# A change to a kernel

A Trainium2 kernel in raw Bass. Each change is traced through the code before it is run; then its result is given, and at the end why.

## The inputs

From the reference program:

~~~python
D_MODEL = 1024
BATCH = 1
SEQ = 1024
DEPTH = 1
D_MIX = D_MODEL
N_BRANCH = 3
LRU_HEADS = 4
LRU_BLOCK = D_MIX // LRU_HEADS
LRU_CONV_WIDTH = 4
LRU_C = 8.0
HGRN_HEADS = 8
HGRN_DK = D_MIX // HGRN_HEADS
HGRN_DV = D_MIX // HGRN_HEADS
HGRN_CHUNK = 64
GATE_CLIP = 30.0
CONF_WIDTH = 31
MEM_LEN = 256
XA_HEADS = 4
XA_HEAD_DIM = D_MODEL // XA_HEADS
D_FF = 4 * D_MODEL
EPS = 1e-6
IN_SPLIT_SIZES = (D_MIX, D_MIX,
                  D_MIX, D_MIX, D_MIX, D_MIX,
                  D_MIX, D_MIX,
                  N_BRANCH * D_MODEL)
N_IN = sum(IN_SPLIT_SIZES)
kernel_name = "hybrid_rglru_hgrn2_conformer_block"
~~~

The reference program's inputs, by name, type and shape:

~~~text
x: float32 [1, 1024, 1024]
mem: float32 [1, 256, 1024]
hgrn_lower_bounds: float32 [1, 1024]
norm_pre_mix: float32 [1, 1024]
norm_post_mix: float32 [1, 1024]
w_in: float32 [1, 1024, 11264]
lru_conv_w: float32 [1, 4, 1024]
lru_conv_b: float32 [1, 1024]
lru_wx: float32 [1, 4, 256, 256]
lru_bx: float32 [1, 1024]
lru_wa: float32 [1, 4, 256, 256]
lru_ba: float32 [1, 1024]
lru_lambda: float32 [1, 1024]
hgrn_norm_g: float32 [1, 128]
conf_dw_w: float32 [1, 31, 1024]
conf_dw_b: float32 [1, 1024]
conf_ln_g: float32 [1, 1024]
conf_ln_b: float32 [1, 1024]
w_branch: float32 [1, 3, 1024, 1024]
w_mix_out: float32 [1, 1024, 1024]
norm_pre_xa: float32 [1, 1024]
norm_post_xa: float32 [1, 1024]
mem_norm_g: float32 [1, 1024]
xa_wq: float32 [1, 1024, 1024]
xa_wkv: float32 [1, 1024, 2048]
xa_wo: float32 [1, 1024, 1024]
norm_pre_mlp: float32 [1, 1024]
norm_post_mlp: float32 [1, 1024]
mlp_w1: float32 [1, 1024, 4096]
mlp_w2: float32 [1, 4096, 1024]
~~~

## The kernel

This version passes the check below. Parts that the changes do not touch are left out, as marked.

~~~python
from contextlib import ExitStack
import concourse.bass as bass
from concourse import mybir
F32 = mybir.dt.float32
F32R = mybir.dt.float32r
U8 = mybir.dt.uint8
ACT = mybir.ActivationFunctionType
ALU = mybir.AluOpType
AX_X = mybir.AxisListType.X
P = 128
D = 1024
T = 1024
M = 256
KB = D // P
HALF = T // 2
CHUNK = 128
NCH = T // CHUNK
LEVELS = 7
CW, LW = 31, 4
# ... lines 20 to 24 left out
XA_HEADS = 4
XA_SCALE = float(D // XA_HEADS) ** -0.5
MT = M // P
ST = HALF // P
(G_PRE_MIX, G_POST_MIX, G_PRE_XA, G_POST_XA, G_PRE_MLP, G_POST_MLP, G_MEM, HLB, LRU_B, LRU_BX,
 LRU_BA, LRU_LAM, HG_G, CONF_B, CONF_G, CONF_LB) = range(16)
LRU_W = 16
CONF_W = LRU_W + LW
NP = CONF_W + CW
# ... lines 34 to 40 left out
N_BR = N_GATE + 3 * KB
N_MIX = N_BR + 2 * 3 * KB
N_Q = N_MIX + 2 * KB
N_WO = N_Q + 2 * KB
# ... lines 45 to 58 left out
        self.eng, self.sem, self.base, self.k = eng, sem, 0, 0
    def at(self, ins):
        ins.then_inc(self.sem, 1)
        self.k += 1
        return self.base + self.k
    def wait(self, value):
        self.eng.wait_ge(self.sem, value)
    def loop(self, per, start=0):
        self.per, self.start, self.before = per, start, self.base + self.k
# ... lines 68 to 78 left out
def build(nc, xT, memT, wall, lru_gates, params, masks, ident_in, out):
    with ExitStack() as ctx:
        def sem(name):
            return ctx.enter_context(nc.semaphore(name))
        def sems(name, n=2):
            return [sem(f"{name}{i}") for i in range(n)]
        origin = -(-nc.sbuf_base // 64) * 64
        def at(name, offset, shape, dt=F32):
            return nc.alloc_sbuf_tensor_at(name, shape, dt, offset=origin + offset)
        ROW = T * 4
        HROW = HALF * 4
        ident = at("ident", 0, [P, P])
        ones = at("ones", 512, [P, P])
        lvmask = at("lvmask", 1024, [P, LEVELS, CHUNK // 2], U8)
        par = at("par", 1472, [P, KB, NP])
        der = at("der", 1472 + 4 * KB * NP, [P, 16, KB])
        small = at("small", 1472 + 4 * KB * NP + 512, [P, 16])
        WGT = 1472 + 4 * KB * NP + 512 + 64
# ... lines 97 to 100 left out
        KV_SLOT = (0, 2, 1, 3)
        M0 = N_CONF // 2
        HT = WGT + 6 * ROW
# ... lines 104 to 106 left out
        CONV = HT + 16 * ROW
        PAD = CW - 1
        UB = (T + PAD + 2) * 4
# ... lines 110 to 115 left out
        ARENA = CONV + 2 * UB + 7 * ROW
# ... lines 117 to 122 left out
        xx = [at(f"xx{h}", CONV + h * 4 * ROW, [P, KB, HALF]) for h in range(2)]
        sqm = at("sqm", ARENA - ROW, [P, 2, HALF])
# ... lines 125 to 157 left out
        for i, name in enumerate(names):
            hg[name] = at(f"hg_{name}", ARENA + i * ROW, [P, T])
        hqp = [at(f"hg_qp{i}", ARENA + 7 * ROW + i * HROW, [P, HALF]) for i in range(2)]
        hg["qs"] = at("hg_qs", CONV, [P, T])
        hg["nw"] = at("hg_nw", CONV + 2 * UB + 6 * ROW, [P, T])
        assert ROW <= UB
        hg["oc"] = at("hg_oc", CONV + 2 * UB + ROW, [P, T])
        hg["rt"] = at("hg_rt", CONV + 2 * UB + 2 * ROW, [P, T])
# ... lines 166 to 173 stand in the diff
        hx_hi = [at(f"hx_hi{h}", HT + h * 8 * ROW, [P, KB, HALF], F32R) for h in range(2)]
        hx_lo = [at(f"hx_lo{h}", HT + h * 8 * ROW + 4 * ROW, [P, KB, HALF], F32R) for h in range(2)]
        kh, kl = (at(f"k_{s}", HT + 2 * i * ROW, [P, KB, M], F32R) for i, s in enumerate(("hi", "lo")))
        vh, vl = (at(f"v_{s}", HT + (4 + 2 * i) * ROW, [P, MT, D], F32R) for i, s in enumerate(("hi", "lo")))
        prob = [at(f"prob{i}", HT + (8 + i) * ROW, [P, ST, M]) for i in range(2)]
        pt_hi = at("pt_hi", HT + 10 * ROW, [P, MT, HALF], F32R)
        pt_lo = at("pt_lo", HT + 11 * ROW, [P, MT, HALF], F32R)
        ps = [ctx.enter_context(nc.psum_tensor(f"ps{u}", [P, T], F32)) for u in range(2)]
# ... lines 182 to 187 stand in the diff
        stat = [xa[:, h * HALF:(h + 1) * HALF] for h in range(2)]
        def half_bank(u, r):
            return ps[u][:, r * HALF:(r + 1) * HALF]
        def dram(name, shape, dt=F32):
            return nc.dram_tensor(name, shape, dt, kind="Internal").ap()
# ... lines 193 to 198 left out
        x_d = dram("x_d", [D, T])
        branch_d = (lru_d, hgrn_d, conv_d)
        def half_pair(d, t, h):
            return d[bass.ds(t, 2), :, h * HALF:(h + 1) * HALF].rearrange("t p n -> p t n")
        def rows_pair(d, j, h):
            return d[2 * j * P:(2 * j + 2) * P, h * HALF:(h + 1) * HALF].rearrange("(t p) n -> p t n", p=P)
# ... lines 205 to 216 left out
        mm_done = sem("mm_done")
        evac = sems("evac")
# ... lines 219 to 225 left out
        h_normed, h_hi_done, h_split = sem("h_normed"), sem("h_hi_done"), sem("h_split")
        conv_done, conv_stored, glu_stored, glu_loaded = sem("conv_done"), sem("conv_stored"), sem("glu_stored"), sems("glu_loaded")
        lg_loaded, lg_split, xc_ready, xc_hi_done, lru_split = (sem(s) for s in ("lg_loaded", "lg_split", "xc_ready", "xc_hi_done", "lru_split"))
        lmm_done, lgate_done, la_ready, ldec_done, lm_ready, lmult_done, ylru_ready = (
            sem(s) for s in ("lmm_done", "lgate_done", "la_ready", "ldec_done", "lm_ready", "lmult_done", "ylru_ready"))
        ylru_stored = sem("ylru_stored")
        hsig, hsigq, hsigg, diag_done, lv_ready, lv_done, lv_free = (
            sem(s) for s in ("hsig", "hsigq", "hsigg", "diag_done", "lv_ready", "lv_done", "lv_free"))
        vtr_done, vtok_done, kr_ready, ktr_done, krt_done, ds_done, state_ready = (
            sem(s) for s in ("vtr_done", "vtok_done", "kr_ready", "ktr_done", "krt_done", "ds_done", "state_ready"))
        out_done, osq_done, oc_done, hstat_done, hrt_done, hy_ready, hy_stored, hy_free = (
            sem(s) for s in ("out_done", "osq_done", "oc_done", "hstat_done", "hrt_done", "hy_ready", "hy_stored", "hy_free"))
        gate_stored = sems("gate_stored")
        csum_ready, cmean_mm, cmean_ready, cdev_ready, cdev_sq, cvar_ready, cvar_mm, cstd_ready = (
            sem(s) for s in ("csum_ready", "cmean_mm", "cmean_ready", "cdev_ready", "cdev_sq",
                             "cvar_ready", "cvar_mm", "cstd_ready"))
        cdev_loaded, y_loaded = sems("cdev_loaded", KB // 2), sems("y_loaded")
# ... lines 243 to 257 stand in the diff
        def _(pe):
            def mm3(out, wh, wl, xh, xl, start, stop):
                nc.tensor.matmul(out, wh, xh, start=start, stop=False)
# ... lines 261 to 265 left out
            def product(u, out, hi, lo, cols=slice(None)):
                for k in range(KB):
                    mm = mm3(out, w_hi[:, u, k], w_lo[:, u, k], hi[:, k, cols], lo[:, k, cols], k == 0, k == KB - 1)
                return mm
            def half_of(u, n):
                cols = slice(n * HALF, (n + 1) * HALF)
                return product(u, ps[u][:, cols], h_hi, h_lo, cols)
            def full_tile(m, u):
# ... lines 274 to 281 stand in the diff
            def half_tiles(m0, hi, lo):
                with pe.Fori(m0 // 2, m0 // 2 + 2) as i:
                    for r in range(2):
                        half_pair(2 * i + r, r, hi, lo)
            def keys_tile(n):
# ... lines 287 to 294 left out
                mm.then_inc(mm_done, 1)
            def values_tile(n):
                slot, group, pair = KV_SLOT[n % 4], (n - KB) // 4, n % 4
# ... lines 298 to 313 left out
            for n in range(2):
                cols = slice(n * HALF, (n + 1) * HALF)
# ... lines 316 to 323 left out
            with pe.Fori(0, KB // 2) as b:
# ... lines 325 to 331 left out
                for p in range(2):
                    for g, acc in enumerate((xa, xb)):
                        if p:
                            pe.wait_ge(lgate_done, 4 * b + g + 1)
                        for n in range(2):
                            cols = slice(n * HALF, (n + 1) * HALF)
# ... lines 338 to 375 left out
            def head_stat(h):
                pe.wait_ge(osq_done, h)
                for n in range(2):
                    cols = slice(n * HALF, (n + 1) * HALF)
# ... lines 380 to 425 left out
            def all_tokens_sum(acc, ready, count, done):
                pe.wait_ge(ready, count)
                for n in range(2):
                    cols = slice(n * HALF, (n + 1) * HALF)
                    mm = nc.tensor.matmul(xa[:, cols], ones[:], acc[:, cols], start=True, stop=True)
                mm.then_inc(done, 1)
            for i in range(6):
                pe.wait_ge(y_split, 4 * (i + 1))
                if i > 1:
                    half_tiles((N_BR + KB * i) // 2, yb_hi[i % 2], yb_lo[i % 2])
                    continue
                for j in range(4):
                    half_pair(N_BR // 2 + 4 * i + j, j % 2, yb_hi[i], yb_lo[i])
                    if i == 0 and j == 0:
# ... lines 440 to 467 stand in the diff
                    if c >= 2:
                        pe.wait_ge(exp_done, c - 1)
                    bank = xb[:, (c % 2) * HALF:(c % 2) * HALF + M]
                    rows = slice(st * P, (st + 1) * P)
# ... lines 472 to 475 left out
            def probs_turn(h, hd):
                i = h * XA_HEADS + hd
                pe.wait_ge(p_ready, ST * (i + 1))
# ... lines 479 to 498 left out
            for h in range(2):
                for u in range(2):
                    pe.wait_ge(evac[u], (N_Q + KB * (h + 1)) // 2)
                scores(h, 0)
                for hd in range(XA_HEADS):
                    if hd + 1 < XA_HEADS:
                        scores(h, hd + 1)
                    probs_turn(h, hd)
                    values(h, hd)
            pe.wait_ge(o_split, 8)
            half_pair(N_WO // 2, 0, yb_hi[0], yb_lo[0])
# ... lines 510 to 535 stand in the diff
            s = Steps(dve, dve_step)
            def done(ins):
                s.wait(s.at(ins))
            def low(out, full, hi):
                return v.tensor_tensor(out, full, hi.bitcast(F32), ALU.subtract)
            def scaled(out, x, gain, r):
                return v.scalar_tensor_tensor(out, x, gain, r, ALU.mult, ALU.mult)
# ... lines 543 to 545 left out
            def add(out, a, b):
                return v.tensor_tensor(out, a, b, ALU.add)
            def mul(out, a, b):
                return v.tensor_tensor(out, a, b, ALU.mult)
            def sub(out, a, b):
                return v.tensor_tensor(out, a, b, ALU.subtract)
            def affine(out, x, a, b):
                return v.tensor_scalar(out, x, a, b, ALU.mult, ALU.add)
            def neg_gain(gain, c):
                return der[:, NEG + NEG_GAINS.index(gain), bass.ds(c, 1)]
# ... lines 556 to 608 left out
            def square_sums(k):
                dve.wait_ge(xsq_done, k + 1)
                if k == 0:
                    ins = v.tensor_copy(x_acc[:], xsq[:, 0])
                else:
                    dve.wait_ge(xacc_done, k)
                    ins = add(x_acc[:], x_acc[:], xsq[:, k % 2])
# ... lines 616 to 624 left out
            def values_low(group, mt):
                i = MT * group + mt
                dve.wait_ge(kv_hi_done, KB + i + 1)
                cols = slice(group * HALF, (group + 1) * HALF)
# ... lines 629 to 782 left out
            def head(h):
# ... lines 784 to 816 left out
                for l in range(2, LEVELS):
                    last = widen(h, l)
# ... lines 819 to 837 left out
            def centred(p):
                idx, j = divmod(p, 4)
                h = BR_ORDER[idx][1]
                cols = slice(h * HALF, (h + 1) * HALF)
# ... lines 842 to 851 left out
            for i in range(KB // 2):
                dve.wait_ge(glu_loaded[i % 2], 16 * (i // 2) + 16)
                cout_free(i + KB // 2, True)
                last = conv_taps(ub[1 - i % 2], 2 * i + 1, range(CW), s.base + s.k)
# ... lines 856 to 876 left out
            for q in range(24):
# ... lines 878 to 886 left out
                for u in range(2):
                    dve.wait_ge(mm_done, 2 * m + u + 1)
                    out_ = slot[:, u] if br else macc[h][:, 2 * j + u]
                    mul(out_, half_bank(u, q % 2), slot[:, u]).then_inc(evac[u], 1)
                if br:
                    if br == 2:
                        dve.wait_ge(g_used, sums_to(4 * BR_ORDER.index((1, h)) + j))
                    for u in range(2):
                        dve.wait_ge(evac[u], m + 1)
                        t = 2 * j + u
                        add(macc[h][:, t], macc[h][:, t], slot[:, u]).then_inc(g_used, 1)
# ... lines 898 to 903 left out
                if q and BR_ORDER[(q - 1) // 4][0] == 2:
                    mixed_low(q - 1)
                if q == 7:
# ... lines 907 to 996 stand in the diff
                c = ST * i + st
# ... lines 998 to 1004 stand in the diff
                dve.wait_ge(exp_done, c + 1)
                done(v.reciprocal(total, total))
                v.tensor_scalar(prob[i % 2][:, st], prob[i % 2][:, st], total, None, ALU.mult).then_inc(p_ready, 1)
            def softmax(i):
                softmax_stat(i, 0)
                for st in range(1, ST):
# ... lines 1011 to 1013 left out
            for h in range(2):
                softmax(h * XA_HEADS)
                for hd in range(XA_HEADS):
                    i = h * XA_HEADS + hd
                    if hd + 1 < XA_HEADS:
                        softmax(i + 1)
                    dve.wait_ge(pt_hi_done, i + 1)
                    low(pt_lo[:], xa[:].rearrange("p (m n) -> p m n", m=MT), pt_hi[:]).then_inc(pt_split, 1)
                    for dt in range(2):
# ... lines 1023 to 1042 stand in the diff
            def down_out(m, h, j, r):
                for u in range(2):
                    t = bass.ds(2 * j + u, 1)
                    dve.wait_ge(mm_done, 2 * m + u + 1)
                    add(xx[h][:, t], xx[h][:, t], half_bank(u, r)).then_inc(evac[u], 1)
            for h in range(2):
# ... lines 1049 to 1060 stand in the diff
                            for r in range(2):
                                down_out(m0 + 2 * i + r, h, 2 * i + r, r)
                    elif b:
                        wait_sum(m0)
                        for j in range(KB // 2):
# ... lines 1066 to 1081 stand in the diff
            s = Steps(act, act_step)
            def done(ins):
                s.wait(s.at(ins))
            def copy(out, x, scale=1.0):
                return a.activation(out, x, ACT.Copy, scale=scale)
            def rsqrt(y, t, x, scale):
                done(a.activation(y, x, ACT.Abs_reciprocal_sqrt, bias=eps, scale=scale))
                return a.activation(t, y, ACT.Square, scale=(scale / 2) ** 0.5)
            for i in range(2):
                act.wait_ge(mem_in[i], 16)
                a.activation(mem_sq[:, 4 * i:4 * i + 4], mem[:, 4 * i:4 * i + 4], ACT.Square).then_inc(mem_sq_done, 1)
# ... lines 1093 to 1104 left out
            def values_high(group):
                act.wait_ge(mem_normed, 1)
                act.wait_ge(mm_done, KB + 4 * (group + 1))
                for mt in range(MT):
                    cols = slice(group * HALF, (group + 1) * HALF)
# ... lines 1110 to 1160 left out
            def state_keys(h):
                act.wait_ge(ktr_done, h)
                last = (NCH - 1) * CHUNK
# ... lines 1164 to 1201 left out
            def branch_high(p):
                idx, j = divmod(p, 4)
                y = yst[p % 2]
                if BR_ORDER[idx][0] == 2:
                    for u in range(2):
                        act.wait_ge(y_pre, KB * BR_ORDER[idx][1] + 2 * j + u + 1)
                        c = 2 * j + u
                        last = s.at(a.activation(y[:, u], y[:, u], ACT.Silu, bias=pc(c, CONF_LB), scale=pc(c, CONF_G)))
# ... lines 1210 to 1231 left out
            for q in range(24):
# ... lines 1233 to 1237 left out
                if q == 0:
                    act.wait_ge(cmean_mm, 1)
                    copy(cmu[:], xa[:], 1.0 / D).then_inc(cmean_ready, 1)
                if 0 < q < 5:
                    for u, buf in enumerate((cout, gbuf)):
# ... lines 1243 to 1248 left out
                        a.activation(buf[:], cdev[:, t], ACT.Square).then_inc(cdev_sq, 1)
                if q and BR_ORDER[(q - 1) // 4][0] == 2:
                    mixed_high(q - 1)
                if q == 7:
# ... lines 1253 to 1324 stand in the diff
                if i >= 2:
                    act.wait_ge(tr_done, i - 1)
                for st in range(ST):
                    c = ST * i + st
# ... lines 1329 to 1336 stand in the diff
                for hd in range(XA_HEADS):
                    i = h * XA_HEADS + hd
                    if hd + 1 < XA_HEADS:
                        exponentials(i + 1)
                    act.wait_ge(tr_done, i + 1)
                    if i:
                        act.wait_ge(pv_done, 2 * i)
                    copy(pt_hi[:], xa[:].rearrange("p (m n) -> p m n", m=MT)).then_inc(pt_hi_done, 1)
# ... lines 1345 to 1376 stand in the diff
                            for r in range(2):
                                j = 2 * i + r
                                for u in range(2):
# ... lines 1380 to 1391 stand in the diff
            pool.wait_ge(w_high, 1)
            for i in runs(pool, (N_END - N_CONF) // 2):
                m = M0 + i
                for u in range(2):
                    pool.wait_ge(w_loaded[u], 16 * i + 16)
                    pool.wait_ge(mm_done, 2 * m + u - 1 if not first(i) else 2 * m + 2 * u - 2)
                    nc.gpsimd.tensor_tensor(small[:, 13:14], small[:, 12:13], small[:, 12:13], ALU.add)
                    nc.gpsimd.tensor_scalar(w_hi[:, u], w_raw[:, u], 1.0, 1.0, ALU.mult, ALU.mult).then_inc(w_high, 1)
                    pool.wait_ge(w_high, 2 * i + u + 2)
                    nc.gpsimd.tensor_tensor(w_lo[:, u], w_raw[:, u], w_hi[:, u].bitcast(F32), ALU.subtract).then_inc(w_split, 1)
# ... lines 1402 to 1563 left out
    lx, ly, hq, hf, hi, hgate, ca, cg = (win[i] for i in range(8))
# ... lines 1565 to 1577 left out
    for kind, b in MLP_ORDER:
        block = slice(b * D, (b + 1) * D)
        wall.append(tiles(w1[:, block] if kind == "up" else w2[block]))
# ... lines 1581 to 1605 left out
~~~

## The check

Each version is built for the chip and then run in the instruction-level simulator with its race detector on. The run must end, and the outputs must be finite and agree with the reference within bounds. A version can fail by a data race, a semaphore race, a deadlock, NaN or inf, wrong values, a read of memory that it has not written, or a refusal by the build. The simulator fills memory that was never written with NaN and refuses most reads of bytes that still belong to an earlier tile.

## Change 1, to the kernel above

~~~diff
--- before.py
+++ after.py
@@ -166,8 +166,11 @@
         yb_hi = [at(f"yb_hi{s}", ARENA + s * 8 * ROW, [P, KB, HALF], F32R) for s in range(2)]
         yb_lo = [at(f"yb_lo{s}", ARENA + s * 8 * ROW + 4 * ROW, [P, KB, HALF], F32R) for s in range(2)]
         yst = [at(f"yst{i}", ARENA + (16 + i) * ROW, [P, 2, HALF]) for i in range(2)]
-        xs = at("xs", ARENA + 16 * ROW, [P, 2, HALF])
-        nt = at("nt", ARENA + 17 * ROW, [P, 2, HALF])
+        nt = [at(f"nt{i}", ARENA + (17 - i) * ROW, [P, 2, HALF]) for i in range(2)]
+        xs_mix = at("xs_mix", ARENA + 8 * ROW, [P, 4, 2, HALF])
+        xs_xa = at("xs_xa", HT + 12 * ROW, [P, 4, 2, HALF])
+        xs_end = at("xs_end", HT, [P, 4, 2, HALF])
+        xs_of = (xs_mix, xs_mix, xs_xa, xs_xa, xs_xa, xs_end)
         nacc = [at(f"nacc{h}", ARENA + 18 * ROW + h * HROW, [P, HALF]) for h in range(2)]
         rn = [at(f"rn{h}", ARENA + 19 * ROW + h * HROW, [P, HALF]) for h in range(2)]
         assert origin + ARENA + 20 * ROW <= nc.sbuf_usable_end, (origin + ARENA + 20 * ROW, nc.sbuf_usable_end)
@@ -182,6 +185,7 @@
         xa = ctx.enter_context(nc.psum_tensor("xa", [P, T], F32))
         xb = ctx.enter_context(nc.psum_tensor("xb", [P, T], F32))
         cacc = [xa, xb]
+        sums = [xb[:, h * HALF:(h + 1) * HALF] for h in range(2)]
         def key_bank(n):
             return ps[n % 2][:, n // 2 % 2 * HALF:n // 2 % 2 * HALF + M]
         spare = [ps[u][:, HALF:] for u in range(2)]
@@ -243,15 +247,16 @@
         y_pre, y_hi_done, y_split = (sem(s) for s in ("y_pre", "y_hi_done", "y_split"))
         g_loaded = sems("g_loaded")
         g_used, mg_hi_done, mg_split = (sem(s) for s in ("g_used", "mg_hi_done", "mg_split"))
-        sq_done = sem("sq_done")
+        sq_done, sum_used, root_cols = sem("sq_done"), sem("sum_used"), sem("root_cols")
         nacc_ready, nstat_done, nrt_done = sems("nacc_ready"), sems("nstat_done"), sems("nrt_done")
-        xs_loaded, x_new, xnsq_done, xn_used, x_stored = (sem(s) for s in ("xs_loaded", "x_new", "xnsq_done", "xn_used", "x_stored"))
-        hn_ready, hn_hi_done, hx_split = sem("hn_ready"), sem("hn_hi_done"), sem("hx_split")
+        xs_loaded = sems("xs_loaded", 4)
+        x_new, xnsq_done, xn_used, x_stored = (sem(s) for s in ("x_new", "xnsq_done", "xn_used", "x_stored"))
+        hn_hi_done, hx_split = sem("hn_hi_done"), sem("hx_split")
         q_hi_done, kv_loaded = sem("q_hi_done"), sem("kv_loaded")
         sc_done, nmax_ready, exp_done, p_ready, tr_done, pt_hi_done, pt_split, pv_done, o_hi_done, o_split = (
             sem(s) for s in ("sc_done", "nmax_ready", "exp_done", "p_ready", "tr_done", "pt_hi_done", "pt_split",
                              "pv_done", "o_hi_done", "o_split"))
-        relu_done, ff_hi_done, ff_split, ysq_done = (sem(s) for s in ("relu_done", "ff_hi_done", "ff_split", "ysq_done"))
+        ffsq_done, ff_hi_done, ff_split, ysq_done = (sem(s) for s in ("ffsq_done", "ff_hi_done", "ff_split", "ysq_done"))
         out_stored = sem("out_stored")
         block = ctx.enter_context(nc.Block())
         @block.tensor
@@ -274,8 +279,10 @@
                 take(m, u)
                 half_of(u, 0)
                 half_of(u, 1).then_inc(mm_done, 1)
-            def half_pair(m, r, hi, lo):
-                for u in range(2):
+            def half_pair(m, r, hi, lo, between=None):
+                for u in range(2):
+                    if u and between:
+                        between()
                     pe.wait_ge(w_split, 2 * (m - M0) + u + 1)
                     pe.wait_ge(evac[u], max(m - 1, N_BR // 2) if type(m) is int else m - 1)
                     product(u, half_bank(u, r), hi, lo).then_inc(mm_done, 1)
@@ -440,28 +447,29 @@
                         all_tokens_sum(cmu, csum_ready, KB, cmean_mm)
                     if i == 1 and j == 2:
                         all_tokens_sum(crs, cvar_ready, KB, cvar_mm)
-            def norm_stat(h, q):
+            def post_stat(c):
+                h, q = c % 2, 2 * (c // 2) + 1
                 pe.wait_ge(nacc_ready[h], q)
                 nc.tensor.matmul(stat[h], ones[:], nacc[h][:], start=True, stop=True).then_inc(nstat_done[h], 1)
-            def with_norm(n0, hi, lo, h=None, q=None):
+            def pre_stat(c):
+                h, q = c % 2, 2 * (c // 2) + 2
+                pe.wait_ge(nacc_ready[h], q)
+                nc.tensor.matmul(stat[h], ones[:], nacc[h][:], start=True, stop=True).then_inc(nstat_done[h], 1)
+            def half_stage(n0, hi, lo, c=None):
                 m = n0 // 2
-                if h is None:
-                    half_tiles(m, hi, lo)
-                    return
-                half_pair(m, 0, hi, lo)
-                norm_stat(h, q)
-                half_pair(m + 1, 1, hi, lo)
-                half_pair(m + 2, 0, hi, lo)
-                norm_stat(h, q + 1)
-                half_pair(m + 3, 1, hi, lo)
+                half_pair(m, 0, hi, lo, (lambda: post_stat(c)) if c is not None else None)
+                for j in range(1, 4):
+                    half_pair(m + j, j % 2, hi, lo)
+                if c is not None and c < 4:
+                    pre_stat(c)
             pe.wait_ge(mg_split, 8)
-            with_norm(N_MIX, hx_hi[0], hx_lo[0])
+            half_stage(N_MIX, hx_hi[0], hx_lo[0])
             pe.wait_ge(mg_split, 16)
-            with_norm(N_MIX + KB, hx_hi[1], hx_lo[1], 0, 1)
+            half_stage(N_MIX + KB, hx_hi[1], hx_lo[1], 0)
             pe.wait_ge(hx_split, 4)
-            with_norm(N_Q, hx_hi[0], hx_lo[0], 1, 1)
+            half_stage(N_Q, hx_hi[0], hx_lo[0], 1)
             pe.wait_ge(hx_split, 8)
-            with_norm(N_Q + KB, hx_hi[1], hx_lo[1])
+            half_stage(N_Q + KB, hx_hi[1], hx_lo[1])
             def scores(h, hd):
                 for st in range(ST):
                     c = (h * XA_HEADS + hd) * ST + st
@@ -510,26 +518,20 @@
             pe.wait_ge(o_split, 16)
             for j in range(1, 4):
                 half_pair(N_WO // 2 + j, j % 2, yb_hi[0], yb_lo[0])
-            with_norm(N_WO + KB, yb_hi[1], yb_lo[1], 0, 3)
+            half_stage(N_WO + KB, yb_hi[1], yb_lo[1], 2)
             for h in range(2):
                 n0 = N_MLP + h * 2 * FFB * KB
                 pe.wait_ge(hx_split, 8 + 4 * (h + 1))
                 for kind, b in MLP_ORDER:
-                    if kind == "up":
-                        if b == 0 and h == 0:
-                            with_norm(n0, yb_hi[h], yb_lo[h], 1, 3)
-                        elif b == 0:
-                            half_pair(n0 // 2, 0, yb_hi[h], yb_lo[h])
-                            norm_stat(0, 5)
-                            for j in range(1, 4):
-                                half_pair(n0 // 2 + j, j % 2, yb_hi[h], yb_lo[h])
-                        else:
-                            with_norm(n0, yb_hi[h], yb_lo[h])
+                    if kind == "up" and b == 0:
+                        half_stage(n0, yb_hi[h], yb_lo[h], 3 + h)
+                    elif kind == "up":
+                        half_tiles(n0 // 2, yb_hi[h], yb_lo[h])
                     else:
                         pe.wait_ge(ff_split, KB * (FFB * h + b + 1))
-                        with_norm(n0, hx_hi[b % 2], hx_lo[b % 2])
+                        half_tiles(n0 // 2, hx_hi[b % 2], hx_lo[b % 2])
                     n0 += KB
-            norm_stat(1, 5)
+            post_stat(5)
         @block.vector
         def _(dve):
             v = nc.vector
@@ -907,90 +909,98 @@
                     dve.wait_ge(cstd_ready, 1)
                     done(newton(crs[:], cout[:], xa[:], 1.0 / D))
             mixed_low(23)
-            def sum_out(turn, h, j):
-                n = KB * turn + 2 * j
+            def post_sums(c, j):
+                h = c % 2
                 for u in range(2):
                     t = 2 * j + u
-                    dve.wait_ge(sq_done, n + u + 1)
-                    if t == KB - 1:
-                        v.tensor_copy(xx[h][:, t], half_bank(u, j % 2)).then_inc(evac[u], 1)
                     if t == 0:
-                        ins = v.tensor_copy(nacc[h][:], sqm[:, u])
+                        continue
+                    dve.wait_ge(sq_done, KB * c + t + 1)
+                    if t > 1:
+                        dve.wait_ge(sum_used, 6 * c + t - 1)
+                    if t < KB - 1:
+                        add(sums[h], sums[h], sqm[:, u]).then_inc(sum_used, 1)
                     else:
-                        ins = add(nacc[h][:], nacc[h][:], sqm[:, u])
-                    if t < KB - 1:
-                        done(ins)
-                        v.tensor_copy(xx[h][:, t], half_bank(u, j % 2)).then_inc(evac[u], 1)
-                    else:
-                        ins.then_inc(nacc_ready[h], 1)
-            def recip(h, q):
+                        add(nacc[h][:], sums[h], sqm[:, u]).then_inc(nacc_ready[h], 1)
+            def root(c, q):
+                h = c % 2
                 dve.wait_ge(nrt_done[h], q)
                 done(newton(rn[h][:], nacc[h][:], stat[h], 1.0 / D))
-            def new_squares(c, j):
+            def residual(c, j):
                 h = c % 2
+                pair = xx[h][:, 2 * j:2 * j + 2]
+                if c < 4:
+                    if j == 0:
+                        for u in range(2):
+                            dve.wait_ge(evac[u], (N_MIX, N_MIX + KB, N_WO, N_WO + KB)[c] // 2 + 4)
+                    both = rn[h][:].rearrange("p (o n) -> p o n", o=1).to_broadcast([P, 2, HALF])
+                    last = s.at(mul(pair, pair, both))
+                else:
+                    for u in range(2):
+                        t = 2 * j + u
+                        last = s.at(scaled(xx[h][:, t], xx[h][:, t], par[:, t, G_POST_MLP:G_POST_MLP + 1], rn[h][:]))
+                s.wait(last)
+                dve.wait_ge(xs_loaded[j], 16 * (c + 1))
+                sub(pair, xs_of[c][:, j], pair).then_inc(x_new, 1)
+            def pre_low(c, j):
+                h, gain = c % 2, (G_PRE_XA, G_PRE_MLP)[c // 2]
+                hi, lo = ((hx_hi, hx_lo), (yb_hi, yb_lo))[c // 2]
+                for u in range(2):
+                    t = 2 * j + u
+                    dve.wait_ge(hn_hi_done, KB * c + t + 1)
+                    ins = v.scalar_tensor_tensor(lo[h][:, t], xx[h][:, t], par[:, t, gain:gain + 1], hi[h][:, t].bitcast(F32),
+                                                 ALU.mult, ALU.subtract)
+                ins.then_inc(hx_split, 1)
+            def pre_sums(c, j):
+                h = c % 2
+                sq = nt[j % 2]
                 dve.wait_ge(xnsq_done, 4 * c + j + 1)
                 if j == 0:
-                    ins = add(nacc[h][:], nt[:, 0], nt[:, 1])
+                    ins = add(sums[h], sq[:, 0], sq[:, 1])
                 else:
-                    done(add(nacc[h][:], nacc[h][:], nt[:, 0]))
-                    ins = add(nacc[h][:], nacc[h][:], nt[:, 1])
-                if j < 3:
-                    ins.then_inc(xn_used, 1)
-                    dve.wait_ge(xn_used, 3 * c + j + 1)
-                else:
-                    ins.then_inc(nacc_ready[h], 1)
-            def residual(c, pairs):
-                h, gain = c % 2, (G_POST_MIX, G_POST_XA, G_POST_MLP)[c // 2]
-                for j in pairs:
-                    for u in range(2):
-                        t = 2 * j + u
-                        last = s.at(scaled(xx[h][:, t], xx[h][:, t], par[:, t, gain:gain + 1], rn[h][:]))
-                    s.wait(last)
-                    dve.wait_ge(xs_loaded, 16 * (4 * c + j + 1))
-                    sub(xx[h][:, 2 * j:2 * j + 2], xs[:], xx[h][:, 2 * j:2 * j + 2]).then_inc(x_new, 1)
-                    if c < 4 and j:
-                        new_squares(c, j - 1)
-                if c < 4 and 3 in pairs:
-                    new_squares(c, 3)
-            def renorm(c, pairs):
-                h, gain = c % 2, (G_PRE_XA, G_PRE_MLP)[c // 2]
-                hi, lo = ((hx_hi, hx_lo), (yb_hi, yb_lo))[c // 2]
-                dve.wait_ge(x_new, 4 * c + 4)
-                if pairs[0]:
-                    dve.wait_ge(hx_split, 4 * c + pairs[0])
-                for j in pairs:
-                    tmp = (nt, xs)[j % 2]
-                    for u in range(2):
-                        t = 2 * j + u
-                        ins = scaled(tmp[:, u], xx[h][:, t], neg_gain(gain, t), rn[h][:])
-                    ins.then_inc(hn_ready, 1)
-                for j in pairs:
-                    tmp = (nt, xs)[j % 2]
-                    dve.wait_ge(hn_hi_done, 4 * c + j + 1)
-                    low(lo[h][:, 2 * j:2 * j + 2], tmp[:], hi[h][:, 2 * j:2 * j + 2]).then_inc(hx_split, 1)
-            def beside(c, q, pair):
-                h = c % 2
+                    dve.wait_ge(xn_used, 3 * c + j)
+                    done(add(sums[h], sums[h], sq[:, 0]))
+                    ins = add(sums[h] if j < 3 else nacc[h][:], sums[h], sq[:, 1])
+                ins.then_inc(xn_used if j < 3 else nacc_ready[h], 1)
+            def chain(c, pair):
+                q = 2 * (c // 2) + 1
+                root(c, q)
+                residual(c, 0)
+                residual(c, 1)
                 pair(0)
-                recip(h, q)
-                residual(c, (0, 1))
+                pre_low(c, 0)
+                residual(c, 2)
+                pre_low(c, 1)
+                pre_sums(c, 0)
+                residual(c, 3)
+                pre_low(c, 2)
+                pre_sums(c, 1)
                 pair(1)
-                residual(c, (2, 3))
+                pre_low(c, 3)
+                pre_sums(c, 2)
+                pre_sums(c, 3)
                 pair(2)
-                if c < 4:
-                    recip(h, q + 1)
-                    renorm(c, (0, 1))
                 pair(3)
-                if c < 4:
-                    renorm(c, (2, 3))
+                root(c, q + 1)
             def queries_out(h, j):
                 for u in range(2):
                     t = 2 * j + u
                     dve.wait_ge(q_hi_done, KB * h + t + 1)
                     low(yb_lo[h][:, t], half_bank(u, j % 2), yb_hi[h][:, t]).then_inc(evac[u], 1)
+            def token_roots(h):
+                cols = slice(4 * h, 4 * h + 4)
+                view = nacc[h][:].rearrange("p (s n) -> p s n", n=P)
+                done(v.tensor_tensor(view, rn[h][:].rearrange("p (s n) -> p s n", n=P),
+                                     ident[:].rearrange("p (o n) -> p o n", o=1).to_broadcast([P, ST, P]), ALU.mult))
+                done(v.tensor_reduce(der[:, 15, cols], view, AX_X, ALU.add))
+                done(v.tensor_scalar(der[:, 14, cols], der[:, 15, cols], XA_SCALE, None, ALU.mult))
+                v.tensor_scalar(der[:, 15, cols], der[:, 14, cols], -1.0, None, ALU.mult).then_inc(root_cols, 1)
             for j in range(4):
-                sum_out(0, 0, j)
-            beside(0, 1, lambda j: sum_out(1, 1, j))
-            beside(1, 1, lambda j: queries_out(0, j))
+                post_sums(0, j)
+            chain(0, lambda j: post_sums(1, j))
+            token_roots(0)
+            chain(1, lambda j: queries_out(0, j))
+            token_roots(1)
             for j in range(4):
                 queries_out(1, j)
             def softmax_stat(i, st):
@@ -998,7 +1008,9 @@
                 bank = xb[:, (c % 2) * HALF:(c % 2) * HALF + M]
                 dve.wait_ge(sc_done, c + 1)
                 done(v.tensor_reduce(small[:, c % 4:c % 4 + 1], bank, AX_X, ALU.max))
-                v.tensor_scalar(small[:, 4 + c % 4:5 + c % 4], small[:, c % 4:c % 4 + 1], -XA_SCALE, None, ALU.mult).then_inc(nmax_ready, 1)
+                col = 4 * (i // XA_HEADS) + st
+                v.tensor_scalar(small[:, 4 + c % 4:5 + c % 4], small[:, c % 4:c % 4 + 1], der[:, 14, col:col + 1], None,
+                                ALU.mult).then_inc(nmax_ready, 1)
             def softmax_div(i, st):
                 c = ST * i + st
                 total = small[:, 8 + c % 4:9 + c % 4]
@@ -1023,20 +1035,36 @@
                         t = 2 * hd + dt
                         dve.wait_ge(o_hi_done, 2 * i + dt + 1)
                         low(yb_lo[h][:, t], spare[dt], yb_hi[h][:, t]).then_inc(o_split, 1)
-            dve.wait_ge(x_stored, 16 * 8)
             for j in range(4):
-                sum_out(2, 0, j)
-            beside(2, 3, lambda j: sum_out(3, 1, j))
-            def up_out(m, h, b, j, r):
+                post_sums(2, j)
+            chain(2, lambda j: post_sums(3, j))
+            def up_relu(m, h, b, j, r):
                 for u in range(2):
                     n = KB * (FFB * h + b) + 2 * j + u
-                    dve.wait_ge(relu_done, n + 1)
-                    mul(sqm[:, u], sqm[:, u], half_bank(u, r)).then_inc(evac[u], 1)
+                    dve.wait_ge(mm_done, 2 * m + u + 1)
+                    if b or h or type(j) is not int or j:
+                        dve.wait_ge(ff_split, n - 1)
+                    v.scalar_tensor_tensor(sqm[:, u], half_bank(u, r), 0.0, rn[h][:], ALU.max, ALU.mult).then_inc(evac[u], 1)
+            def up_low(h, b, j):
                 for u in range(2):
                     n = KB * (FFB * h + b) + 2 * j + u
                     t = bass.ds(2 * j + u, 1)
                     dve.wait_ge(ff_hi_done, n + 1)
                     low(hx_lo[b % 2][:, t], sqm[:, u], hx_hi[b % 2][:, t]).then_inc(ff_split, 1)
+            def first_up(m0, h, j):
+                if j:
+                    up_low(h, 0, j - 1)
+                up_relu(m0 + j, h, 0, j, j % 2)
+            def last_chain(c, pair):
+                root(c, 5)
+                residual(c, 0)
+                pair(0)
+                residual(c, 1)
+                residual(c, 2)
+                pair(1)
+                residual(c, 3)
+                pair(2)
+                pair(3)
             def wait_sum(m):
                 for u in range(2):
                     dve.wait_ge(evac[u], m)
@@ -1049,12 +1077,13 @@
                 m0 = (N_MLP + h * 2 * FFB * KB) // 2
                 for kind, b in MLP_ORDER:
                     if kind == "up" and b == 0:
-                        c = 3 + h
-                        beside(c, (3, 5)[h], lambda j: up_out(m0 + j, h, b, j, j % 2))
+                        (last_chain if h else chain)(3 + h, lambda j: first_up(m0, h, j))
+                        up_low(h, 0, 3)
                     elif kind == "up":
                         with dve.Fori(0, KB // 4) as i:
                             for r in range(2):
-                                up_out(m0 + 2 * i + r, h, b, 2 * i + r, r)
+                                up_relu(m0 + 2 * i + r, h, b, 2 * i + r, r)
+                                up_low(h, b, 2 * i + r)
                     elif 0 < b < FFB - 1:
                         wait_sum(m0)
                         with dve.Fori(0, KB // 4) as i:
@@ -1066,16 +1095,16 @@
                             down_out(m0 + j, h, j, j % 2)
                             dve.wait_ge(ysq_done, 4 * h + j + 1)
                             if j == 0:
-                                done(add(nacc[h][:], sqm[:, 0], sqm[:, 1]))
+                                done(add(sums[h], sqm[:, 0], sqm[:, 1]))
                             else:
-                                done(add(nacc[h][:], nacc[h][:], sqm[:, 0]))
-                                ins = add(nacc[h][:], nacc[h][:], sqm[:, 1])
+                                done(add(sums[h], sums[h], sqm[:, 0]))
+                                ins = add(sums[h] if j < 3 else nacc[h][:], sums[h], sqm[:, 1])
                                 if j < 3:
                                     done(ins)
                                 else:
                                     ins.then_inc(nacc_ready[h], 1)
                     m0 += KB // 2
-            beside(5, 5, lambda j: None)
+            last_chain(5, lambda j: None)
         @block.scalar
         def _(act):
             a = nc.scalar
@@ -1253,72 +1282,83 @@
                     act.wait_ge(cvar_mm, 1)
                     rsqrt(crs[:], cout[:], xa[:], 1.0 / D).then_inc(cstd_ready, 1)
             mixed_high(23)
-            def squares(turn, h, j):
-                m = (N_MIX, N_MIX + KB, N_WO, N_WO + KB)[turn] // 2 + j
-                if j == 0 and turn:
-                    act.wait_ge(nacc_ready[1 - h], (0, 1, 1, 3)[turn])
-                for u in range(2):
+            def post_evict(c, j):
+                h, gain = c % 2, (G_POST_MIX, G_POST_XA)[c // 2]
+                m = (N_MIX, N_MIX + KB, N_WO, N_WO + KB)[c] // 2 + j
+                if j == 0 and c < 2:
+                    act.wait_ge(mg_split, KB * (c + 1))
+                elif j == 0:
+                    act.wait_ge(hx_split, 4 * (c - 1))
+                    act.wait_ge(nacc_ready[h], 2)
+                    act.wait_ge(x_stored, 16 * 8)
+                for u in range(2):
+                    t = 2 * j + u
                     act.wait_ge(mm_done, 2 * m + u + 1)
-                    act.wait_ge(evac[u], m)
-                    a.activation(sqm[:, u], half_bank(u, j % 2), ACT.Square).then_inc(sq_done, 1)
-            def norm_root(h, q):
+                    if t > 2:
+                        act.wait_ge(sum_used, 6 * c + t - 2)
+                    elif t and c:
+                        act.wait_ge(nacc_ready[1 - h], 2 * ((c - 1) // 2) + 1)
+                    a.activation(sqm[:, u] if t else sums[h], half_bank(u, j % 2), ACT.Square).then_inc(sq_done, 1)
+                    a.activation(xx[h][:, t], half_bank(u, j % 2), ACT.Identity, scale=par[:, t, gain:gain + 1]).then_inc(evac[u], 1)
+            def norm_root(c, q):
+                h = c % 2
                 act.wait_ge(nstat_done[h], q)
                 rsqrt(rn[h][:], nacc[h][:], stat[h], 1.0 / D).then_inc(nrt_done[h], 1)
             def load_residual(c, j):
-                act.dma_start(xs[:], rows_pair(xT if c < 2 else x_d, j, c % 2)).then_inc(xs_loaded, 16)
+                act.dma_start(xs_of[c][:, j], rows_pair(xT if c < 2 else x_d, j, c % 2)).then_inc(xs_loaded[j], 16)
             def new_x(c, j):
                 h = c % 2
                 act.wait_ge(x_new, 4 * c + j + 1)
-                if j < 3:
-                    load_residual(c, j + 1)
                 pair = xx[h][:, 2 * j:2 * j + 2]
                 if c >= 4:
                     act.dma_start(rows_pair(out, j, h), pair).then_inc(out_stored, 16)
                     return
                 act.dma_start(rows_pair(x_d, j, h), pair).then_inc(x_stored, 16)
-                if j:
-                    act.wait_ge(xn_used, 3 * c + j)
-                a.activation(nt[:], pair, ACT.Square).then_inc(xnsq_done, 1)
-            def normed_high(c, j):
-                hi = (hx_hi, yb_hi)[c // 2][c % 2]
-                act.wait_ge(hn_ready, 4 * c + j + 1)
-                copy(hi[:, 2 * j:2 * j + 2], (nt, xs)[j % 2][:]).then_inc(hn_hi_done, 1)
-            def beside(c, q, pair):
-                h = c % 2
-                if c == 0:
-                    act.wait_ge(y_split, 24)
-                elif c < 5:
-                    act.wait_ge(hx_split, 4 * min(c, 4))
-                else:
-                    act.wait_ge(x_new, 20)
-                if c >= 2:
-                    act.wait_ge(x_stored, 16 * 8 * (c // 2))
-                load_residual(c, 0)
+                if c % 2 == 0:
+                    load_residual(c + 1, j)
+                gain, hi = (G_PRE_XA, G_PRE_MLP)[c // 2], (hx_hi, yb_hi)[c // 2][h]
+                for u in range(2):
+                    t = 2 * j + u
+                    a.activation(hi[:, t], xx[h][:, t], ACT.Identity, scale=par[:, t, gain:gain + 1]).then_inc(hn_hi_done, 1)
+                if j > 1:
+                    act.wait_ge(xn_used, 3 * c + j - 1)
+                elif c:
+                    act.wait_ge(nacc_ready[1 - h], 2 * ((c - 1) // 2) + 2)
+                a.activation(nt[j % 2][:], pair, ACT.Square).then_inc(xnsq_done, 1)
+            def chain(c, pair):
+                q = 2 * (c // 2) + 1
+                norm_root(c, q)
                 pair(0)
-                norm_root(h, q)
                 new_x(c, 0)
                 new_x(c, 1)
+                new_x(c, 2)
                 pair(1)
-                new_x(c, 2)
                 new_x(c, 3)
                 pair(2)
-                if c < 4:
-                    norm_root(h, q + 1)
-                    normed_high(c, 0)
-                    normed_high(c, 1)
                 pair(3)
-                if c < 4:
-                    normed_high(c, 2)
-                    normed_high(c, 3)
+                norm_root(c, q + 1)
+            def last_chain(c, pair):
+                norm_root(c, 5)
+                new_x(c, 0)
+                pair(0)
+                new_x(c, 1)
+                new_x(c, 2)
+                pair(1)
+                new_x(c, 3)
+                pair(2)
+                pair(3)
             def queries_high(h, j):
                 for u in range(2):
                     t = 2 * j + u
                     act.wait_ge(mm_done, N_Q + KB * h + t + 1)
                     copy(yb_hi[h][:, t], half_bank(u, j % 2)).then_inc(q_hi_done, 1)
+            act.wait_ge(mm_done, N_MIX)
             for j in range(4):
-                squares(0, 0, j)
-            beside(0, 1, lambda j: squares(1, 1, j))
-            beside(1, 1, lambda j: queries_high(0, j))
+                load_residual(0, j)
+            for j in range(4):
+                post_evict(0, j)
+            chain(0, lambda j: post_evict(1, j))
+            chain(1, lambda j: queries_high(0, j))
             for j in range(4):
                 queries_high(1, j)
             def exponentials(i):
@@ -1329,8 +1369,10 @@
                     bank = xb[:, (c % 2) * HALF:(c % 2) * HALF + M]
                     if c >= 4:
                         act.wait_ge(p_ready, c - 3)
+                    act.wait_ge(root_cols, i // XA_HEADS + 1)
                     act.wait_ge(nmax_ready, c + 1)
-                    a.activation(prob[i % 2][:, st], bank, ACT.Exp, bias=small[:, 4 + c % 4:5 + c % 4], scale=XA_SCALE,
+                    col = 4 * (i // XA_HEADS) + st
+                    a.activation(prob[i % 2][:, st], bank, ACT.Exp, bias=small[:, 4 + c % 4:5 + c % 4], scale=der[:, 15, col:col + 1],
                                  accum_out=small[:, 8 + c % 4:9 + c % 4]).then_inc(exp_done, 1)
             for h in range(2):
                 exponentials(h * XA_HEADS)
@@ -1345,32 +1387,32 @@
                     for dt in range(2):
                         act.wait_ge(pv_done, 2 * i + dt + 1)
                         copy(yb_hi[h][:, 2 * hd + dt], spare[dt]).then_inc(o_hi_done, 1)
+            act.wait_ge(x_stored, 16 * 8)
             for j in range(4):
-                squares(2, 0, j)
-            beside(2, 3, lambda j: squares(3, 1, j))
-            def up_relu(m, h, b, j, r):
+                load_residual(2, j)
+            for j in range(4):
+                post_evict(2, j)
+            chain(2, lambda j: post_evict(3, j))
+            def up_square(m, h, b, j):
+                for u in range(2):
+                    act.wait_ge(evac[u], m + 1)
+                    a.activation(sqm[:, u], sqm[:, u], ACT.Square).then_inc(ffsq_done, 1)
                 for u in range(2):
                     n = KB * (FFB * h + b) + 2 * j + u
-                    if b == 0 and h == 0 and type(j) is int and j == 0:
-                        act.wait_ge(nacc_ready[1], 3)
-                    elif b == 0 and type(j) is int and j == 0:
-                        act.wait_ge(nacc_ready[0], 5)
-                    else:
-                        act.wait_ge(ff_split, n - 1)
-                    act.wait_ge(mm_done, 2 * m + u + 1)
-                    a.activation(sqm[:, u], half_bank(u, r), ACT.Relu).then_inc(relu_done, 1)
-                for u in range(2):
-                    act.wait_ge(evac[u], m + 1)
+                    act.wait_ge(ffsq_done, n + 1)
                     copy(hx_hi[b % 2][:, bass.ds(2 * j + u, 1)], sqm[:, u]).then_inc(ff_hi_done, 1)
             for h in range(2):
                 m0 = (N_MLP + h * 2 * FFB * KB) // 2
                 for kind, b in MLP_ORDER:
                     if kind == "up" and b == 0:
-                        beside(3 + h, (3, 5)[h], lambda j: up_relu(m0 + j, h, b, j, j % 2))
+                        if h:
+                            act.wait_ge(mm_done, 2 * m0)
+                            for j in range(4):
+                                load_residual(4, j)
+                        (last_chain if h else chain)(3 + h, lambda j: up_square(m0 + j, h, b, j))
                     elif kind == "up":
-                        with act.Fori(0, KB // 4) as i:
-                            for r in range(2):
-                                up_relu(m0 + 2 * i + r, h, b, 2 * i + r, r)
+                        with act.Fori(0, KB // 2) as j:
+                            up_square(m0 + j, h, b, j)
                     elif b == 0:
                         act.wait_ge(x_stored, 16 * 16)
                         with act.Fori(0, KB // 4) as i:
@@ -1380,12 +1422,16 @@
                                     act.wait_ge(mm_done, 2 * (m0 + j) + u + 1)
                                     copy(xx[h][:, bass.ds(2 * j + u, 1)], half_bank(u, r)).then_inc(evac[u], 1)
                     elif b == FFB - 1:
+                        if h:
+                            act.wait_ge(mm_done, 2 * m0)
+                            for j in range(4):
+                                load_residual(5, j)
                         for j in range(4):
                             for u in range(2):
                                 act.wait_ge(evac[u], m0 + j + 1)
                             a.activation(sqm[:], xx[h][:, 2 * j:2 * j + 2], ACT.Square).then_inc(ysq_done, 1)
                     m0 += KB // 2
-            beside(5, 5, lambda j: None)
+            last_chain(5, lambda j: None)
         @block.gpsimd
         def _(pool):
             nc.gpsimd.memset(small[:, 12:13], 0.0).then_inc(w_high, 1)
~~~

### Trace

1. Hunks in order.
 - SBUF: `xs` is replaced by `xs_mix` (ARENA+8 ROW), `xs_xa` (HT+12 ROW) and `xs_end` (HT), four rows each; `nt` becomes two buffers.
 - PSUM: `sums` names the two banks of `xb`.
 - Semaphores: `xs_loaded` becomes four. `sum_used`, `root_cols`, `ffsq_done` appear. `hn_ready`, `relu_done` go.
 - PE: `half_pair` gains `between`; `post_stat`/`pre_stat` write `stat[h]`.
 - DVE: `post_sums`, `residual`, `pre_low`, `pre_sums`, `chain`, `token_roots`, softmax scale columns in `der`, `up_relu`/`up_low`, final sums in `sums[h]`.
 - ACT: `post_evict` now evacuates the mix and output projections, `new_x` loads ahead, `exponentials` reads `der`, and `up_square` replaces the old ReLU.

2. Do the new residual buffers land on live bytes? `xs_mix` covers `yb_hi[1]`. `load_residual(0, j)` follows `act.wait_ge(mm_done, N_MIX)`, so every branch matmul has read it. The next write under the other name, `queries_high(1, j)`, follows ACT's wait on `x_new` 8, after the last read. `xs_xa` covers `hx_lo[1]`. The load for c=2 follows all attention, hence the Q matmuls, and `pt_lo` ends at HT+12 ROW. The load for c=4 waits `mm_done` 2*m0, past the last down of half 0. `xs_end` covers `hx_hi[0]`; at the last down (b=3) the matmuls read `hx[1]`. Each `xs_loaded[j]` has one load in flight and the wait is 16*(c+1). Closed.

3. Is `xb` free for `sums`? For c=0, ACT writes `sums[0]` at t=0, and DVE waits `sq_done` 2 before adding at t=1. For c=1 the bank is the other one. PE's `scores(0, 0)` writes `xb` only after `pre_stat(1)` waited `nacc_ready[1]` 2, the last read of `sums[1]`. For c=2 ACT waits `nacc_ready[0]` 2, and behind the exponentials it has waited `tr_done` 8, which PE raises after `p_ready` and DVE raises that after `exp_done`. Closed, and no add takes two PSUM inputs.

4. Square buffers. t=1 uses `sqm[:, 1]`, t=2 `sqm[:, 0]`. At t=3 the wait is `sum_used` 6c+1, given by the add at t=1; at t=7 it is 6c+5, from t=5. For c>0, t=1 and t=2 wait for the `nacc_ready` that ends the other half's `post_sums`. `nt[j % 2]` for j=2 waits `xn_used` 3c+1, after `pre_sums(c, 0)`. Closed.

5. Does a chain deadlock? For chain(0), ACT goes root, evict(1,0), new_x 0..2, evict(1,1), new_x 3. DVE goes root, residual 0,1, sums(1,0), low 0, residual 2, low 1, pre_sums 0, residual 3, low 2, pre_sums 1, sums(1,1). new_x(0,2) needs `xn_used` 1, from pre_sums 0, which needs only new_x(0,0). new_x(0,3) needs `xn_used` 2 from pre_sums 1, before DVE's pair 1. In chain(3), `up_low(h, 0, 0)` in DVE's pair 1 needs ACT's pair 0, which needs DVE's pair 0. No cycle.

6. Signs. The removed `renorm` used `neg_gain` with `rn`, and `sub(pair, xs, pair)` adds the branch only if `rn` is negative. `der[:, 14]` is then minus the scale, fit for the bias, and `der[:, 15]` is its negation. The product with a negative `rn` in `up_relu` is squared. The values agree.

7. `evac[u]` is now raised by ACT in `post_evict` as well as by DVE, so each handover between engines has to be ordered, because PE waits only `evac[u]` ≥ m-1.
 - Branches to c=0: ACT issues `mixed_high(23)` first; its waits stand in left-out lines, but it consumes `macc` after DVE's add, which itself waits `evac` m+1.
 - c=1 to the queries: DVE waits `q_hi_done`, raised by ACT after its evictions. Ordered.
 - Queries to c=2: PE's scores wait `evac`, and ACT saw their results. Ordered.
 - c=3 to the first up: `root(3, 3)` waits `nrt_done`, raised after `post_evict(3, 3)`. Ordered.

8. Handover inside the MLP: down with b=0 is evacuated by ACT, `copy(xx[h]..., half_bank(u, r)).then_inc(evac[u], 1)`. What orders DVE behind it if an up stage comes next? Before, DVE waited `relu_done`, raised by an ACT ReLU issued after those copies, and then raised `evac`. The removed block takes that wait along. Now the up stage with b>0 runs `dve.wait_ge(mm_done, 2 * m + u + 1)` and `dve.wait_ge(ff_split, n - 1)`, then the product `.then_inc(evac[u], 1)`.

9. Let the up stage start at tile m and ACT's last down tile be m-1. PE's matmul m waited `evac[u]` ≥ m-1, which covers tiles up to m-2 only. `mm_done` therefore does not show that the copy of m-1 is finished. `ff_split` n-1 counts DVE's own lows of the previous up, whose ACT part lies before the down copies. No line makes DVE wait for ACT's tile m-1. `wait_sum(m0)` would, but it is called only in down stages.

10. Consequence: PE's next wait, for tile m+1, is `evac[u]` ≥ m. From m-1, either ACT's increment for tile m-1 or DVE's for tile m meets it. If DVE's comes first, PE writes the r=1 bank that ACT may still be reading. The Trainium skill says the engines run independently and meet only through semaphores, so timing (a product is far longer than one copy) does not order them. A race detector sees a wait that two unordered increments can meet, then perhaps the bank conflict behind it.

11. Does an up stage follow down 0? `MLP_ORDER` is left out. Ups alternate between `hx_hi[b % 2]`, so up 2 must come after down 0. In an order that runs one up ahead (up 0, up 1, down 0, up 2) the handover is direct, as it is in strict alternation. An order with down 1 right after down 0 would pass through `wait_sum` and close it. The first is likelier, since it lets PE work while the splits of a block finish.

12. Weighing. Steps 2 to 6 close, and the earlier `evac` handovers are ordered. The one open place is the ACT-to-DVE handover on `evac` after down block 0, where removing `relu_done` left no order. It depends on an unseen order but holds for the likely ones, on every schedule as far as the detector's ordering goes. The forecast is a semaphore race on `evac`, with some room for a pass.

Verdict before the run: it fails with a semaphore race (chance of passing: 32 in 100).

### Result

The version failed with a semaphore race.

~~~text
SemaphoreRace: PE (I-4812) waits for semaphore $117 evac0 >= 112, which can be met by Activation (I-11177) (incremented it to 112) and also by DVE (I-9109) (incremented it to 113): on hardware the wait may pass after either.
~~~

## Trying a fix

Steps 9 and 10 found it: Activation's 112 on `evac0` is the last `copy` of down block 0, DVE's 113 the next up's first `up_relu`, and PE's `half_pair` waits between. DVE must await Activation's final count before that up; `wait_sum(m0)` supplies exactly this.

~~~diff
--- before.py
+++ after.py
@@ -1081,4 +1081,5 @@
                         up_low(h, 0, 3)
                     elif kind == "up":
+                        wait_sum(m0)
                         with dve.Fori(0, KB // 4) as i:
                             for r in range(2):
~~~

With `evac[u]` at `m0` before the loop, DVE's first increment there follows every Activation copy of the preceding down, in both halves. Where DVE evacuated the preceding stage, its own increments meet the wait. No cycle arises: Activation's copies need only PE's earlier matmuls and finished stores. Counts and space are unchanged. The remaining risk is a fault in the second half or the last chains that the first race hid; the buffers recounted there look ordered. Chance of passing: 84 in 100.

The patched version passed the check.

The run bears out the cause, and the patch cures the fault: DVE's turn on `evac` now starts behind Activation's. The patched version was not run on a chip. "the last `copy` of down block 0" rests on left-out lines, since `MLP_ORDER` is not printed and the message names no tile; the pass agrees with it, because the added wait stands only before the ups with `b` above 0. `wait_sum(m0)` also holds u = 0 for `evac[1]`, so that overlap is given up; the change otherwise stays whole.

## Why change 1 failed

The rule comes from the message: a wait must not be one that two unordered increments can meet. An increment that the wait did not count is safe behind the wait or behind the increments it counted; DVE's was behind neither. Before the change `dve.wait_ge(relu_done, n + 1)` gave that order.

On a chip, PE could write the bank ACT still reads, which the PSUM page calls a collision. That needs ACT's copy to outlast a whole product, so harm is possible but unlikely (not run).

The trace in hindsight. The forecast was right; steps 9 and 10 decided it. One clause of step 5 is too narrow: `pre_sums` 0 itself waits only for `new_x(0, 0)`, but on DVE it stands behind `pre_low(0, 1)`, which waits for `new_x(0, 1)`. ACT issues that before `new_x(0, 2)`, so the step's conclusion of no cycle holds.

Step 11 guessed the left-out `MLP_ORDER`. The result settles that an ACT-to-DVE handover exists without order, though it does not print the list. Step 7 rested on left-out lines for `mixed_high(23)`. The patched version passed, so the handovers closed in step 7 raised no objection in the simulator. The bank conflict of step 10 was not reported.

To carry over. When a change removes a wait between two engines that take turns incrementing one counter, or gives some of its increments to another engine, check each change of turn. The new incrementer's first increment is safe behind the old one's last, or behind every wait that counts increments of the old one but not the new one. A consumer that lags by one tile does not supply that order.
